# A change to a kernel

A Trainium2 kernel in raw Bass. Each change is traced through the code before it is run; then its result is given, and at the end why.

## The inputs

From the reference program:

~~~python
D_MODEL = 1024
BATCH = 1
SEQ = 256
DEPTH = 2
DEC_BATCH = 8
DEC_SEQ = 8
PAST_LEN = 1024
PAGE_SIZE = 128
N_A_LAYERS = DEPTH // 2
N_B_LAYERS = DEPTH - N_A_LAYERS
POOL_WINDOWS = (2, 4, 8, 16)
N_POOL_GROUPS = len(POOL_WINDOWS)
POOL_GROUP_DIM = D_MODEL // N_POOL_GROUPS
POOL_STATE = max(POOL_WINDOWS) - 1
N_HEADS = 16
HEAD_DIM = D_MODEL // N_HEADS
N_KV_HEADS = 4
HEADS_PER_KV = N_HEADS // N_KV_HEADS
CMP_BLOCK = 32
CMP_STRIDE = 16
CMP_HIDDEN = 2 * HEAD_DIM
SEL_BLOCK = 64
N_SEL = 16
WINDOW = 512
Q_BLOCK = 128
SEL_Q_BLOCK = 64
N_PAGED_SLOTS = 4
ROPE_THETA = 10000.0
SCALE = HEAD_DIM ** -0.5
N_GROUPS = 4
EXPERTS_PER_GROUP = 4
N_EXPERTS = N_GROUPS * EXPERTS_PER_GROUP
D_EXPERT = 512
TOP_K_INNER = 2
EPS = 1e-6
NEG = -1e30
TINY = 1e-30
BIG = 1e4
kernel_name = 'yoco_pool_nsa_hmoe_step'
~~~

The reference program's inputs, by name, type and shape:

~~~text
x_prompt: float32 [1, 256, 1024]
x_sample: float32 [8, 8, 1024]
state_pool: float32 [1, 8, 15, 1024]
cache_kv: float32 [80, 128, 4, 4, 64]
page_table: int32 [8, 8]
state_win: float32 [8, 512, 2, 4, 64]
norm_mix: float32 [2, 1024]
norm_ffn: float32 [2, 1024]
pool_w: float32 [1, 4, 256, 256]
pool_scale: float32 [1, 1024]
kv_norm: float32 [1024]
w_kv: float32 [1024, 1536]
k_norm: float32 [3, 64]
cmp_pe: float32 [2, 32, 64]
cmp_w1: float32 [2, 2048, 128]
cmp_b1: float32 [2, 128]
cmp_w2: float32 [2, 128, 64]
w_qg: float32 [1, 1024, 1072]
q_norm: float32 [1, 64]
w_o: float32 [1, 1024, 1024]
router_group: float32 [2, 1024, 4]
router_expert: float32 [2, 1024, 16]
w_gate_up: float32 [2, 16, 1024, 1024]
w_down: float32 [2, 16, 512, 1024]
~~~

## The kernel

This version passes the check below. Parts that the changes do not touch are left out, as marked.

~~~python
import math
from contextlib import ExitStack, contextmanager
import concourse.bass as bass
from concourse import mybir
F32 = mybir.dt.float32
F32R = mybir.dt.float32r
I32 = mybir.dt.int32
ALU = mybir.AluOpType
ACT = mybir.ActivationFunctionType
AX = mybir.AxisListType
P = 128
D = 1024
KD = D // P
SEQ, NSEQ, STEPS = 256, 8, 8
NEWTOK = NSEQ * STEPS
TOK = SEQ + NEWTOK
TILE_ROWS = (P, P, NEWTOK)
NT = len(TILE_ROWS)
PAST, PAGE = 1024, 128
NPAGE = PAST // PAGE
# ... lines 21 to 24 left out
GD = D // NPOOL
HD, NH, NKV = 64, 16, 4
HPG = NH // NKV
CHUNK = 16
HID = 2 * HD
NCP = SEQ // CHUNK - 1
# ... lines 31 to 36 left out
EPS = 1e-6
# ... lines 38 to 50 left out
class Map:
    WKV, WQG = 0, 12288
    HEADS = 20864
    KVROWS = HEADS + NT * 24 * HD
    WINROWS = KVROWS + NT * 4 * NKV * HD
    QROPE = 31248
    XT2 = 35344
    GAIN24 = XT2 + KD * TOK
    SQ = GAIN24 + 24 * HD
# ... lines 60 to 63 left out
    KTP = 8192
    KTN = KTP + 2 * 2 * SEQ
    VP = KTN + 2 * 2 * NEWTOK
    GS = VP + 2 * 2 * NKV * 3 * HD
# ... lines 68 to 73 left out
    CKT = BIAS + 4
    PRC = CKT + 2 * 64
    SQB = 18368
    PE = 45152
    VNEW = 18700
    SMALL = VNEW + NKV * HD
# ... lines 80 to 84 left out
    PC = CV + 2 * NKV * HD
    DIAG = PC + 2 * 64
# ... lines 87 to 92 stand in the diff
    PTC = HEADS
    PTP = PTC + 2 * NKV * P + NKV * HD
    PP = 25088
class Steps:
    def __init__(self, eng, sem, base=0):
        self.eng, self.sem, self.n, self.base = eng, sem, 0, base
    def add(self, ins):
        ins.then_inc(self.sem, 1)
        self.n += 1
        self.eng.wait_ge(self.sem, self.base + self.n)
def build(nc, I, O):
    with ExitStack() as ctx:
        def sb(name, shape, dtype=F32):
            return ctx.enter_context(nc.sbuf_tensor(name, shape, dtype))
        M = {}
# ... lines 108 to 110 left out
        M["stat"] = sb("row_stats", [P, 64])
        M["gates"] = sb("gates", [P, NT, 3 * NH])
# ... lines 113 to 116 left out
        M["ps"] = [ctx.enter_context(nc.psum_tensor(f"bank{i}", [P, 512], F32)) for i in range(8)]
# ... lines 118 to 149 left out
def new_sem(nc, M, name):
    M["sems"].append(nc.alloc_semaphore(name))
# ... lines 152 to 156 left out
def const(M, name, rows=P):
    table, at, w = CONST[name]
    return M[table][0:rows, at:at + w]
def row_sums(act, scratch, stat, src, summed, rooted, scaled):
    for i, rows in enumerate(TILE_ROWS):
# ... lines 162 to 166 left out
HIDDEN_FIRST = (2, 4, 6)
PROMPT_TILES = (1, 0)
def pool_operands(M):
    A, at = M["A"], 6 * D
# ... lines 171 to 174 left out
class Ahead:
# ... lines 176 to 178 left out
        at = lambda unit, n: words[:, unit * 2 * D:unit * 2 * D + n]
        self.W1 = at(self.FREE + 4, 4096).rearrange("p (k h i n) -> p k h i n", k=2, h=2, i=8)
        self.RAW = [at(u, 4096).rearrange("p (g k n) -> p g k n", g=NPAGE, k=2) for u in (self.FREE + 2, self.FREE)]
        self.last = at(self.FREE, 512).rearrange("p (k n) -> p k n", k=2)
        self.pages_in = new_sem(nc, M, "page_ids_landed")
        self.w_in = [new_sem(nc, M, f"ahead_weights_landed{k}") for k in range(2)]
        self.raw_in = [new_sem(nc, M, f"ahead_pages_landed{s}") for s in range(len(HIDDEN_FIRST))]
        self.odd_in = new_sem(nc, M, "ahead_odd_pages_landed")
        self.hidden, self.copied = new_sem(nc, M, "ahead_hidden_ready"), new_sem(nc, M, "ahead_hidden_copied")
        self.stored = new_sem(nc, M, "ahead_hidden_stored")
    def load_weights(self, sp, I, kind):
        sp.dma_start(self.W1[:, kind].rearrange("p h i n -> p (h i n)"), I["cmp_w1_rows"][kind]).then_inc(self.w_in[kind], 16)
    def load_pages(self, eng, I, M, s, pages, landed):
        for pg in pages:
            which = page_id(eng, I, M, HIDDEN_FIRST[s], pg, "pages_raw")
            eng.dma_start(self.RAW[s % 2][:, pg], I["pages_raw"][bass.ds(which, 1)].rearrange("a p n -> p (a n)"))\
                .then_inc(landed, 16)
    def hide(self, nc, pe, M, lo, hi):
        for q in range(lo, hi):
            s, kind, half, part = q // 8, q // 4 % 2, q // 2 % 2, q % 2
            if q % 4 == 0:
                if kind == 0:
                    pe.wait_ge(self.raw_in[s], 16 * (NPAGE if s else NPAGE // 2))
                    if s == 0:
                        pe.wait_ge(self.odd_in, 16 * (NPAGE // 2))
                if s == 0:
                    pe.wait_ge(self.w_in[kind], 16)
                else:
                    pe.wait_ge(self.copied, 2 * (s - 1) + kind + 1)
            n = NKV * NPAGE * (PAGE // CHUNK)
            at = M["ps"][6 + kind][:, 1 - half:1 - half + n].rearrange("p (g n c) -> p g n c", g=NKV, n=NPAGE)
            for i in range(4 * part, 4 * part + 4):
                rhs = self.RAW[s % 2][:, :, kind, i * 32:(i + 1) * 32].rearrange("p n (g c) -> p g n c", g=NKV)
                last = pe.matmul(at, self.W1[:, kind, half, i, :], rhs, start=(half + i == 0), stop=(half + i == 8),
                                 skip_group_check=True)
            if q % 4 == 3:
                last.then_inc(self.hidden, 1)
# ... lines 216 to 221 left out
def pool_mixer(nc, I, O, M):
    A, H, XT, ps, ahead = M["A"], M["H"], M["XT"], M["ps"], M["ahead"]
    gain, pscale, SP, PM, PW = pool_operands(M)
    XN = A[:, 2 * D:5 * D].rearrange("p (i n) -> p i n", i=NT)
    at = 6 * D + NPOOL * NPM + NPOOL * 2 * GD
    scratch, prod = XN[:, 0, :], A[:, at:at + D]
    stat = M["stat"]
    S = STATE * NSEQ
    with ExitStack() as ctx:
# ... lines 231 to 235 left out
        cleared, summed, scaled, rooted = sem("stats_cleared"), sem("pool_summed"), sem("pool_scaled"), sem("pool_rooted")
# ... lines 237 to 239 left out
        block = ctx.enter_context(nc.Block())
# ... lines 241 to 257 stand in the diff
            sp.dma_start(M["gT"][:, :, :], I["gainsT"]).then_inc(consts_in, 16)
            sp.dma_start(router_place(M).rearrange("p k n -> p (k n)"), I["router_rows"][0]).then_inc(consts_in, 16)
            ahead.load_pages(sp, I, M, 1, range(NPAGE), ahead.raw_in[1])
            sp.dma_start(O["new_pool_sample"][0, :, 0:STATE - STEPS, :],
                         I["state_pool"][0, :, STEPS:STATE, :]).then_inc(stored, 16)
            sp.wait_ge(xn_ready, NT)
            sp.dma_start(O["new_pool_prompt"][0, 0], XN[P - STATE:P, 1, :]).then_inc(stored, 16)
            for b in range(NSEQ):
                sp.dma_start(O["new_pool_sample"][0, b, STATE - STEPS:STATE, :],
                             XN[b * STEPS:(b + 1) * STEPS, 2, :]).then_inc(stored, 16)
# ... lines 268 to 272 left out
        def _(act):
# ... lines 274 to 287 left out
        def _(dve):
# ... lines 289 to 296 left out
            V.tensor_scalar(stat[:, 4:4 + NT], stat[:, 0:NT], 1.0 / D, EPS, ALU.mult, ALU.add).then_inc(scaled, 1)
            dve.wait_ge(rooted, 1)
# ... lines 299 to 304 left out
            for i, rows in enumerate(TILE_ROWS):
                for half in range(2):
                    dve.wait_ge(projected, 2 * i + half + 1)
                    cols = slice(half * 512, half * 512 + 512)
                    st.add(V.tensor_tensor(prod[0:rows, cols], ps[2 + (2 * i + half) % 4][0:rows, :],
                                           pscale[0:rows, cols], ALU.mult))
                    V.tensor_tensor(H[0:rows, i, cols], H[0:rows, i, cols], prod[0:rows, cols], ALU.add).then_inc(added, 1)
# ... lines 312 to 318 stand in the diff
                if c >= 2:
                    pe.wait_ge(mix_copied, c - 1)
                cs, g, bank = slice(c * P, c * P + P), c * P // GD, ps[c % 2]
                pe.matmul(bank[:, 0:SEQ], XN[:, 0, cs], PM[:, g, 0:SEQ], start=True, stop=False)
                pe.matmul(bank[:, 0:SEQ], XN[:, 1, cs], PM[:, g, SEQ:2 * SEQ], start=False, stop=True)
                pe.matmul(bank[:, SEQ:TOK], SP[0:S, cs], PM[0:S, g, 2 * SEQ:2 * SEQ + NEWTOK],
# ... lines 325 to 331 stand in the diff
                for half in range(2):
# ... lines 333 to 342 left out
def row_rstd(nc, dve, st, stat, summed, scaled, rooted, width):
    dve.wait_ge(summed, NT)
    nc.vector.tensor_scalar(stat[:, 4:4 + NT], stat[:, 0:NT], 1.0 / width, EPS, ALU.mult, ALU.add)\
        .then_inc(scaled, 1)
# ... lines 347 to 367 left out
def load_unit(sp, I, M, layer, n):
    pair, j = divmod(n, UNITS)
    if j < KD:
        e, at, src = 2 * pair + j // 4, 2 * P * (j % 4), I["w_gate_up"]
    else:
        e, at, src = 2 * pair + j % 2, 2 * P * ((j - KD) // 2), I["w_down"]
    sp.dma_start(M["ring"][:, n % RING], src[layer][e, at:at + 2 * P, :].rearrange("(a p) n -> p a n", p=P))\
        .then_inc(M["unit_in"][n % RING], 16)
def ffn(nc, I, O, M, layer):
    with ExitStack() as ctx:
        def sb(name, shape, dtype=F32):
            return ctx.enter_context(nc.sbuf_tensor(f"ffn{layer}_{name}", shape, dtype))
        R = {
# ... lines 381 to 391 left out
    H, XT, ps, stat, XP = M["H"], M["XT"], M["ps"], M["stat"], R["xp"]
# ... lines 393 to 395 left out
    ident, first, ahead = const(M, "ident"), const(M, "first"), M["ahead"]
# ... lines 397 to 399 left out
        summed, scaled, rooted, chain = sem("summed"), sem("scaled"), sem("rooted"), sem("chain")
        high, low, turned, by_dve, by_act = (sem("high_ready"), sem("low_ready"), sem("turned"), sem("copied_by_dve"),
                                             sem("copied_by_act"))
        columns, lt_ready = sem("logit_columns_ready"), sem("logit_columns_copied")
# ... lines 404 to 572 left out
    H, XP, stat, rows = M["H"], R["xp"], M["stat"], TILE_ROWS[i]
    if high is not None:
        dve.wait_ge(high, i + 1)
    dst = XP[0:rows, 1, i, :] if i < NT - 1 else XP[NEWTOK:P, 0, i, :]
# ... lines 577 to 579 left out
    at, T = [0], {}
# ... lines 581 to 598 left out
    V, T = nc.vector, router_tables(R)
    st = Steps(dve, chain)
# ... lines 601 to 641 left out
def moe(nc, I, O, M, R, layer):
    H, ps, XP, RW = M["H"], M["ps"], R["xp"], M["ring"]
    ident, slots = const(M, "ident"), const(M, "slots")
# ... lines 645 to 647 left out
    with ExitStack() as ctx:
        def sb(name, shape, dtype=F32):
# ... lines 650 to 678 left out
        listed, over_done, y_stored, comb, stat = (sem("over_listed"), sem("over_done"), sem("y_stored"), R["comb_over"],
                                                   M["stat"])
# ... lines 681 to 684 left out
        def over_list(eng, n, body, before=None, behind=None):
# ... lines 686 to 881 left out
        def _(act):
            A = nc.scalar
# ... lines 884 to 1011 left out
def view(M, at, *dims):
    n = 1
    for d in dims:
        n *= d
    names = "abcd"[:len(dims)]
    if at < Map.UPPER:
        assert at + n <= Map.UPPER
        v = M["arena"][:, KD * TOK + at:KD * TOK + at + n]
    else:
        v = M["A"][:, at - Map.UPPER:at - Map.UPPER + n]
    if len(dims) == 1:
        return v
    return v.rearrange(f"p ({' '.join(names)}) -> p {' '.join(names)}", **dict(zip(names, dims)))
def stage_attention(nc, I, O, M):
    M["weights_in"] = M["kv_in"] + [new_sem(nc, M, f"projection_weights_landed{c}") for c in range(2)]
    M["rows_stored"] = new_sem(nc, M, "projection_rows_stored")
    M["cmp_weights_in"], M["cmp_rows_in"] = new_sem(nc, M, "compression_weights_landed"), new_sem(nc, M, "chunk_rows_landed")
    M["cmp_small_in"] = new_sem(nc, M, "compression_small_landed")
    M["raw_in"] = [new_sem(nc, M, f"raw_pages_landed{s}") for s in range(2)]
    M["sequence_in"] = [new_sem(nc, M, f"sequence_landed{s}") for s in range(2)]
    project(nc, I, O, M)
    prompt = PromptHeads(nc, M)
    samples(nc, I, O, M, prompt)
    attend_prompt(nc, I, M, prompt)
def project(nc, I, O, M):
    XT, XT2, ps, stat = M["XT"], view(M, Map.XT2, KD, TOK), M["ps"], M["stat"]
    WKV, WQG = view(M, Map.WKV, 3, KD, 2 * NKV * HD), view(M, Map.WQG, KD, NH * HD + 3 * NH)
    H, gT, scratch = M["H"], M["gT"], view(M, Map.QROPE, D)
# ... lines 1040 to 1046 stand in the diff
    sin = const(M, "sin").rearrange("p (i d) -> p i d", i=NT)
    KW = NKV * HD
    chunks = [(XT2, WKV[:, 0], 0, 512), (XT2, WKV[:, 1], 0, 512), (XT2, WKV[:, 2], 0, 512),
              (XT, WQG, 0, 512), (XT, WQG, 512, 512), (XT, WQG, 1024, 3 * NH)]
    NC = len(chunks)
    orders = [range(NC)] * (NT - 1) + [(1, 2, 3, 4, 0, 5)]
# ... lines 1053 to 1059 stand in the diff
    KTP, KTN = view(M, Map.KTP, 4, SEQ), view(M, Map.KTN, 4, NEWTOK)
    VP, VNEW = view(M, Map.VP, 2, 2, NKV, 3 * HD), view(M, Map.VNEW, NKV * HD)
    GS, GL = view(M, Map.GS, 3, NSEQ), view(M, Map.GATEL, 3, NH, STEPS)
# ... lines 1063 to 1074 stand in the diff
        for which in range(2):
            for j in range(2):
                batches.append(([query_pair(which, i, j, h) for h in range(HPG)], P,
                                QT[which][:, j, :, i * P:(i + 1) * P]))
        batches.append(([key_pair(br, i, j) for br in range(2) for j in range(2)], P, KTP[:, :, i * P:(i + 1) * P]))
    for which in range(2):
        for j in range(2):
            batches.append(([query_pair(which, 2, j, h) for h in range(HPG)], NEWTOK, QS[which][:, j]))
    batches.append(([key_pair(br, 2, j) for br in range(2) for j in range(2)], NEWTOK, KTN))
    NB = len(batches)
    LATE = 10
    with ExitStack() as ctx:
        sem = lambda n: new_sem(nc, M, "proj_" + n)
        weights_in, gains_in = M["weights_in"], sem("gains_landed")
        product, copied, parts = sem("product_ready"), sem("product_copied"), sem("part_copied")
        squared, scaled, rooted = sem("squares_ready"), sem("mean_ready"), sem("root_ready")
        gained = sem("gains_entered")
        chain, roped, kv_stored, stored = sem("chain"), sem("rows_roped"), sem("prompt_rows_stored"), M["rows_stored"]
        turned, by_dve, by_act = sem("batch_turned"), sem("batch_copied_by_dve"), sem("batch_copied_by_act")
# ... lines 1094 to 1099 left out
        def _(sp):
# ... lines 1101 to 1104 left out
            for lo, hi, src in ((0, 4, I["k_norm"][1:2, :]), (4, 8, I["k_norm"][2:3, :]), (8, 24, I["q_norm"][0:1, :])):
                sp.dma_start(GAIN[:, lo:hi, :], src.unsqueeze(1).broadcast_to([1, hi - lo, HD])
                             .broadcast_to([P, hi - lo, HD])).then_inc(gains_in, 16)
# ... lines 1108 to 1111 left out
            sp.dma_start(O["new_win_sample"][:, 0:WIN - STEPS], I["state_win"][:, STEPS:WIN]).then_inc(stored, 16)
            W1 = view(M, Map.W1, 2, 2, 8, HID)
            CR = view(M, Map.CHUNKS, 2, 2 * NKV * HD)
            rows_of = O["new_kv_prompt"][0, :, 0:2].rearrange("(c i r) k g d -> i c r (k g d)", r=2, i=CHUNK // 2)
            for i in range(NT):
                if i == 2:
                    sp.wait_ge(kv_stored, 32)
                    for x in range(CHUNK // 2):
                        sp.dma_start(CR[x * (NCP + 1):(x + 1) * (NCP + 1)], rows_of[x]).then_inc(M["cmp_rows_in"], 16)
                    sp.wait_ge(turned, 1)
# ... lines 1122 to 1128 stand in the diff
                sp.dma_start(O["new_kv_prompt"][0, i * P:(i + 1) * P].rearrange("t s g d -> t (s g d)"),
                             KV[:, i, :]).then_inc(kv_stored, 16)
                sp.dma_start(O["new_win_prompt"][0, i * P:(i + 1) * P].rearrange("t s g d -> t (s g d)"),
                             WN[:, i, :]).then_inc(stored, 16)
        @block.tensor
        def _(pe):
            def turn_rows(i):
                rows = TILE_ROWS[i]
# ... lines 1137 to 1148 left out
            for i in range(NT - 1):
                for c in orders[i]:
# ... lines 1151 to 1163 left out
                    bank, _ = place(i, c)
# ... lines 1165 to 1169 left out
            for m in range(0, NC, 2):
                for k in range(KD):
                    for x in range(2):
                        T, W, at, w = chunks[orders[NT - 1][m + x]]
                        bank, r = place(NT - 1, m + x)
                        last = pe.matmul(bank[r, 0:w], T[:, k, SEQ:TOK], W[:, k, at:at + w], start=(k == 0), stop=(k == KD - 1))
                        if k == KD - 1:
                            last.then_inc(product, 1)
            for n, (srcs, w, dst) in enumerate(batches):
                if n == 0:
                    pe.wait_ge(copied, 2 * NC)
                    pe.wait_ge(roped, 2)
                if n == LATE:
                    pe.wait_ge(roped, 3)
                if 4 <= n < LATE + 4:
                    pe.wait_ge(by_act, n - 3)
# ... lines 1186 to 1192 stand in the diff
            for br in range(3):
                last = pe.matmul(ps[6][:, br * NSEQ:(br + 1) * NSEQ], GL[0:NEWTOK, br].rearrange("p h t -> p (h t)"),
                                 seqsel, start=True, stop=True)
            last.then_inc(gsum, 1)
        def copy_batch(n, on_act):
            srcs, w, dst = batches[n]
            src = ps[n % 4][:, 0:4 * w].rearrange("p (m t) -> p m t", m=4)
# ... lines 1200 to 1240 stand in the diff
                act.wait_ge(turned, n + 1)
                copy_batch(n, True).then_inc(by_act, 1)
        @block.vector
        def _(dve):
            V = nc.vector
            st = Steps(dve, chain)
            def copy_rows(m, T, gi, done):
                i, half = divmod(m, 2)
                rows = TILE_ROWS[i]
                dve.wait_ge(x_turned, m + 1)
                V.tensor_tensor(T[:, 4 * half:4 * half + 4, i * P:i * P + rows],
                                ps[4 + m % 4][:, 0:4 * rows].rearrange("p (k t) -> p k t", k=4),
                                gT[:, gi, 4 * half:4 * half + 4].unsqueeze(2).broadcast_to([P, 4, rows]), ALU.mult).then_inc(done, 1)
            for m in range(4):
                copy_rows(m, XT2, 3, kv_copied)
            row_rstd(nc, dve, st, stat, summed, mean, root, D)
            V.tensor_copy(stat[NEWTOK:P, 14:15], stat[0:NEWTOK, 14:15]).then_inc(scale_in, 1)
            for m in range(4):
                copy_rows(m, XT, 2, q_copied)
            for m in range(4, 2 * NT):
                copy_rows(m, XT2, 3, kv_copied)
# ... lines 1262 to 1294 stand in the diff
                                stepsel.unsqueeze(1).broadcast_to([NEWTOK, NH, STEPS]), ALU.mult).then_inc(gl, 1)
            for n in range(LATE, len(batches), 2):
                dve.wait_ge(turned, n + 1)
                copy_batch(n, False).then_inc(by_dve, 1)
# ... lines 1299 to 1305 stand in the diff
            nc.gpsimd.memset(view(M, Map.QBN, 4 * 2 * P), 0.0)
# ... lines 1307 to 1310 left out
            for i in range(2):
                nc.gpsimd.tensor_copy(VP[:, i, 0, :, HD:2 * HD], KV4[:, i, 3].rearrange("p (g d) -> p g d", g=NKV))
                nc.gpsimd.tensor_copy(VP[:, i, 1, :, HD:2 * HD], WN2[:, i, 1].rearrange("p (g d) -> p g d", g=NKV))
# ... lines 1314 to 1317 left out
HIDDEN_HERE = tuple(b for b in range(NSEQ) if b not in HIDDEN_FIRST)
def load_raw_pages(sp, I, M, b, n):
    RAW, s = view(M, Map.RAW[n], NPAGE, 2 * 256), n % 2
    for pg in range(NPAGE):
        which = page_id(sp, I, M, b, pg, "pages_raw")
        sp.dma_start(RAW[:, pg], I["pages_raw"][bass.ds(which, 1)].rearrange("a p n -> p (a n)")).then_inc(M["raw_in"][s], 16)
def load_sequence(sp, I, M, b, s):
# ... lines 1325 to 1329 left out
    for pg in range(NPAGE):
        which = page_id(sp, I, M, b, pg, "pages_sel")
        sp.dma_start(S[:, pg], I["pages_sel"][bass.ds(which, 1)].rearrange("a p n -> p (a n)")).then_inc(M["sequence_in"][s], 16)
def queries_of(nc, QS, QB, b, s, done):
    for par in range(2):
        half = slice(par * HD, (par + 1) * HD)
        for j in range(2):
            at = (2 * j + par) * HPG * STEPS
            dst = QB[half, s, j, at:at + HPG * STEPS].rearrange("p (h t) -> p h t", h=HPG)
            nc.gpsimd.tensor_copy(dst, QS[half, j, :, bass.ds(b * STEPS, STEPS)]).then_inc(done, 1)
def load_output_weights(sp, I, M, part):
    rows = I["w_o"][0].rearrange("(k p) n -> p k n", p=P)[:, 4 * part:4 * part + 4, :]
    sp.dma_start(view(M, Map.WO[4 * part], 4, D), rows).then_inc(M["wo_late" if part else "wo_in"], 16)
class PromptHeads:
    BANKS = (0, 1, 2, 7)
    def __init__(self, nc, M):
        self.nc, self.ps = nc, M["ps"]
        self.QR, self.KT = view(M, Map.QRT, 2, HPG, SEQ), view(M, Map.KTP, 2, 2, SEQ)
# ... lines 1348 to 1359 left out
    def scores(self, pe, u):
        t, heads = self.pairs[u]
# ... lines 1362 to 1370 left out
        t, heads = self.pairs[u]
        s, K = u % 2, P * (t + 1)
        V = self.nc.vector
# ... lines 1374 to 1385 left out
    def exps(self, act, u):
        t, heads = self.pairs[u]
        s, K = u % 2, P * (t + 1)
        act.wait_ge(self.negmax, u + 1)
        for x in range(2):
            for br in range(2):
                y = 2 * x + br
                pp = self.PP[:, (2 * u + x) % 4, br, 0:K]
                act.activation(pp, pp, ACT.Exp, bias=self.sm[:, s, y:y + 1], scale=SCALE,
                               accum_out=self.sm[:, s, 4 + y:5 + y]).then_inc(self.expd, 1)
def samples(nc, I, O, M, prompt):
    ps, OT = M["ps"], M["XT"]
# ... lines 1398 to 1400 left out
    KV, WN = view(M, Map.KVROWS, NT, 4 * NKV * HD), view(M, Map.WINROWS, NT, 2 * NKV * HD)
# ... lines 1402 to 1405 left out
    HIDB, GIVEN = view(M, Map.HIDB, 2, 256), view(M, Map.GIVEN, 2, 256)
    NB = NCS + 1
    SQ, RS, CKT, PRC = view(M, Map.SQB, 2, NB), view(M, Map.SQB + 128, 2, NB), view(M, Map.CKT, 2, NB), view(M, Map.PRC, NB)
    SCORE, KEY = view(M, Map.SQB + 256, NSB - 3), view(M, Map.SQB + 272, NSB - 3)
    CV, PC = view(M, Map.CV, 2, NKV * HD), view(M, Map.PC, 2, NB)
    GS, VNEW = view(M, Map.GS, 3, NSEQ), view(M, Map.VNEW, NKV * HD)
# ... lines 1412 to 1415 left out
    KTN = view(M, Map.KTN, 2, 2, NEWTOK)
# ... lines 1417 to 1425 left out
    ident, blockones, headsum, iota = const(M, "ident"), const(M, "blockones"), const(M, "headsum"), const(M, "iota")
    newmask, winmask = const(M, "newmask").rearrange("p (b t) -> p b t", b=NSEQ), const(M, "winmask")
    NBLK, NCH, GQ = NKV * NB, NCP + 1, HPG * STEPS
    NEWB, CSC, POOL, TURN, SUM = slice(0, P), slice(P, P + NB), slice(P + NB, 2 * P), slice(2 * P, 3 * P), slice(3 * P, 3 * P + HD)
    CKB, SSB, CVB = ps[7][:, 0:2 * NB], ps[7][:, 2 * NB:4 * NB], ps[7][0:NB, 4 * NB:4 * NB + NKV * HD]
    TILES = [(t * P, P, 0) for t in range(NPAGE)] + [(NEW, P, None)] + [(WCOL + t * P, P, 1) for t in range(WIN // P)]
    with ExitStack() as ctx:
# ... lines 1433 to 1439 left out
        raw_in, sequence_in, given_in = M["raw_in"], M["sequence_in"], sem("given_landed")
        hidden, gelu, ck, cv, cv_out = (sem("hidden_ready"), sem("gelu_ready"), sem("ck_ready"), sem("cv_ready"),
                                        sem("cv_copied"))
        squared, ss, mean, root, ckt = (sem("ck_squared"), sem("ck_summed"), sem("mean_ready"), sem("root_ready"),
# ... lines 1444 to 1449 left out
        scaled, turned, copied, summed, own = (sem("scales_ready"), sem("probs_turned"), sem("turned_copied"),
                                               sem("values_summed"), sem("own_values_copied"))
        pscore, pneg, pexp, pprob, pturned, pcopied = (sem("prompt_cmp_scores_ready"), sem("prompt_cmp_shifted"),
# ... lines 1453 to 1456 left out
        oturned, out, chain, cleared = sem("out_turned"), sem("out_copied"), sem("chain"), sem("mask_ends_cleared")
# ... lines 1458 to 1464 stand in the diff
            sp.dma_start(O["new_kv_sample"].rearrange("b t s g d -> (b t) (s g d)"),
# ... lines 1466 to 1472 stand in the diff
                sp.dma_start(GIVEN.rearrange("p k n -> p (k n)"), M["hidden_first"][s]).then_inc(given_in, 16)
# ... lines 1474 to 1477 left out
            sp.wait_ge(M["rows_stored"], 16 * (4 + NSEQ))
# ... lines 1479 to 1492 left out
        def _(pool):
# ... lines 1494 to 1504 left out
        def _(pe):
# ... lines 1506 to 1513 left out
            def hide_rows():
                pe.wait_ge(rcopied, 2)
                pe.wait_ge(placed, 2)
                for kind in range(2):
                    bank = ps[2 + kind][:, 0:(NKV + 1) * NCP].rearrange("p (g c) -> p g c", g=NKV + 1)
# ... lines 1519 to 1538 left out
            def hide(b, kind, half, lo, hi):
                bank, n = ps[5 + kind], HIDDEN_HERE.index(b)
                if half == 0 and lo == 0:
                    if kind == 0:
                        pe.wait_ge(raw_in[n % 2], 16 * NPAGE * (n // 2 + 1))
                    if n:
                        pe.wait_ge(gelu, 2 * HIDDEN_HERE[n - 1] + kind + 1)
                at = bank[:, 1 - half:1 - half + NBLK].rearrange("p (g n c) -> p g n c", g=NKV, n=NPAGE)
                for i in range(lo, hi):
                    rhs = RAW[n][:, :, kind, i * 32:(i + 1) * 32].rearrange("p n (g c) -> p g n c", g=NKV)
                    last = pe.matmul(at, W1[:, kind, half, i, :], rhs, start=(half + i == 0), stop=(half + i == 8),
                                     skip_group_check=True)
                if half == 1 and hi == 8:
                    last.then_inc(hidden, 1)
# ... lines 1553 to 1586 left out
            def scores(b):
# ... lines 1588 to 1597 left out
                for bank in range(2):
                    groups(ps[bank][:, :], lambda j: SEL[s][:, 4 * bank:4 * bank + 4, j * PAGE:(j + 1) * PAGE]).then_inc(score, 1)
# ... lines 1600 to 1605 left out
                groups(ps[3][:, NEWB], lambda j: KTN[:, :, j, :]).then_inc(score, 1)
            def turn(b, q):
# ... lines 1608 to 1616 stand in the diff
                for m, (at, w, br) in enumerate(TILES[4 * q:4 * q + 4]):
                    cols = slice(m * P, (m + 1) * P)
                    if br is None:
# ... lines 1620 to 1623 left out
                    else:
                        last = pe.matmul(turns[:, cols], PR[b % 2][:, at:at + w], DG[:, br, :], start=True, stop=True)
# ... lines 1626 to 1628 left out
            def values(b):
                s = b % 2
                pe.wait_ge(copied, 4 * b + 4)
# ... lines 1632 to 1736 left out
        def _(act):
            A = nc.scalar
# ... lines 1739 to 1748 left out
            def take_gelu(b):
                if b in HIDDEN_FIRST:
                    act.wait_ge(given_in, 16 * (HIDDEN_FIRST.index(b) + 1))
                for kind in range(2):
# ... lines 1753 to 1756 left out
                    src = ps[5 + kind][:, 1:NBLK + 1] if b in HIDDEN_HERE else GIVEN[:, kind]
# ... lines 1758 to 1791 left out
            act.wait_ge(M["rows_stored"], 16 * (4 + NSEQ))
            take_gelu(0)
            for i in ROUNDS[1:]:
# ... lines 1795 to 1797 left out
                if i == ROUNDS[-1]:
                    act.wait_ge(pneg, 1)
                    act.activation(PCM[:, :, :, 0:NCP], PCM[:, :, :, 0:NCP], ACT.Exp, scale=SCALE).then_inc(pexp, 1)
# ... lines 1801 to 1805 left out
                    square_root(i - 1)
# ... lines 1807 to 1818 stand in the diff
            for t in (1, 0):
# ... lines 1820 to 1822 left out
        def _(dve):
# ... lines 1824 to 1953 left out
                st.add(V.tensor_tensor(csm[:, 2], csm[:, 2], M["gates"][:, 0:2, 0:NH], ALU.mult))
# ... lines 1955 to 1988 left out
def attend_prompt(nc, I, M, prompt):
    ps, OT, H, gates = M["ps"], M["XT"], M["H"], M["gates"]
    VP = view(M, Map.VP, 2, 2, NKV, 3 * HD)
# ... lines 1992 to 1996 left out
    ident = const(M, "ident")
# ... lines 1998 to 2001 left out
    first, second = PROMPT_TILES
# ... lines 2003 to 2007 left out
        scaled, copied, summed, out, chain = (sem("scales_ready"), sem("turned_copied"), sem("values_summed"),
                                              sem("out_copied"), sem("chain"))
        product, shifted, added = sem("out_product_ready"), sem("out_product_shifted"), sem("out_product_added")
# ... lines 2011 to 2136 left out
            def add(src, tile, rows, half):
                hv = H[0:rows, tile, half * 512:(half + 1) * 512]
                V.tensor_tensor(hv, src, hv, ALU.add).then_inc(added, 1)
# ... lines 2140 to 2159 left out
def constant_tables():
# ... lines 2161 to 2165 left out
        table, at, w = CONST[name]
# ... lines 2167 to 2185 left out
    put("seqsel", (r[:, None] // STEPS) == np.arange(NSEQ)[None])
    put("first", np.tile(np.arange(NG, 0, -1), (P, 1)))
# ... lines 2188 to 2191 left out
    put("experts", np.tile(np.arange(NE), (P, 1)))
    half = HD // 2
# ... lines 2194 to 2200 stand in the diff
    return tables
def pooling_matrices():
    import numpy as np
    m = np.zeros((P, NPOOL, NPM), np.float32)
    for g, w in enumerate(POOL_WINDOWS):
        for t in range(SEQ):
            lo = max(t + 1 - w, 0)
            for s in range(lo, t + 1):
# ... lines 2209 to 2225 left out
def kernel(**inputs):
# ... lines 2227 to 2251 left out
    feed, I, O = {}, {}, {}
# ... lines 2253 to 2255 left out
        I[name] = nc.dram_tensor(f"in_{name}", a.shape, mybir.dt.from_np(a.dtype), kind="ExternalInput").ap()
    for name, shape in _OUTS:
        O[name] = nc.dram_tensor(f"out_{name}", shape, F32, kind="ExternalOutput").ap()
# ... lines 2259 to 2261 left out
~~~

## The check

Each version is built for the chip and then run in the instruction-level simulator with its race detector on. The run must end, and the outputs must be finite and agree with the reference within bounds. A version can fail by a data race, a semaphore race, a deadlock, NaN or inf, wrong values, a read of memory that it has not written, or a refusal by the build. The simulator fills memory that was never written with NaN and refuses most reads of bytes that still belong to an earlier tile.

## Change 1, to the kernel above

~~~diff
--- before.py
+++ after.py
@@ -87,6 +87,7 @@
     PT = DIAG + 2 * P
     PROW = (QBR + 512, PT + 14 * P)
     CHUNKS = 42512
+    GAIN12 = CHUNKS + 1024
     UPPER = 34384
     GIVEN = 44640
     WO = tuple(40528 + k * D for k in range(4)) + tuple(34384 + k * D for k in range(4))
@@ -241,17 +242,17 @@
         @block.sync
         def _(sp):
             sp.dma_start(M["pages"][:, :], I["page_ids"]).then_inc(ahead.pages_in, 16)
+            ahead.load_weights(sp, I, 0)
+            sp.wait_ge(ahead.pages_in, 16)
+            ahead.load_pages(sp, I, M, 0, range(0, NPAGE, 2), ahead.raw_in[0])
             for i, rows in enumerate(TILE_ROWS):
                 src = I["x_prompt"][0, i * P:(i + 1) * P, :] if i < 2 else \
                     I["x_sample"].rearrange("b t d -> (b t) d")
                 sp.dma_start(H[0:rows, i, :], src).then_inc(x_in[i], 16)
-            ahead.load_weights(sp, I, 0)
+            ahead.load_weights(sp, I, 1)
             sp.dma_start(gain, I["norm_mix"][0:1, :].broadcast_to([P, D])).then_inc(gain_in, 16)
-            sp.wait_ge(ahead.pages_in, 16)
-            ahead.load_pages(sp, I, M, 0, range(0, NPAGE, 2), ahead.raw_in[0])
             sp.dma_start(PM, I["pool_mats"]).then_inc(mats_in, 16)
             sp.dma_start(SP[0:S, :], I["state_pool"][0].rearrange("b r d -> (b r) d")).then_inc(mats_in, 16)
-            ahead.load_weights(sp, I, 1)
             sp.dma_start(PW, I["pool_w"][0].rearrange("g (k p) n -> p g k n", p=P)).then_inc(weights_in, 16)
             sp.dma_start(pscale, I["pool_scale"][0:1, :].broadcast_to([P, D])).then_inc(scale_in, 16)
             sp.dma_start(M["C"][:, :], I["consts"]).then_inc(consts_in, 16)
@@ -312,7 +313,7 @@
             dve.wait_ge(added, 2 * NT)
         @block.tensor
         def _(pe):
-            ahead.hide(nc, pe, M, 0, 4)
+            ahead.hide(nc, pe, M, 0, 6)
             pe.wait_ge(mats_in, 32)
             pe.wait_ge(xn_ready, NT)
             for c in range(KD):
@@ -325,7 +326,6 @@
                           start=True, stop=False)
                 pe.matmul(bank[:, SEQ:TOK], XN[0:NEWTOK, 2, cs], PM[0:NEWTOK, g, 2 * SEQ + NEWTOK:NPM],
                           start=False, stop=True).then_inc(mixed, 1)
-            ahead.hide(nc, pe, M, 4, 6)
             pe.wait_ge(weights_in, 16)
             pe.wait_ge(mix_copied, KD)
             for i, rows in enumerate(TILE_ROWS):
@@ -1040,7 +1040,8 @@
     HEADS = view(M, Map.HEADS, NT, 24, HD)
     KV, WN = view(M, Map.KVROWS, NT, 4 * NKV * HD), view(M, Map.WINROWS, NT, 2 * NKV * HD)
     QR = view(M, Map.QROPE, NT, NH, HD)
-    GAIN, SQ = view(M, Map.GAIN24, 24, HD), view(M, Map.SQ, 24, HD)
+    GAIN, GAIN12, SQ = view(M, Map.GAIN24, 24, HD), view(M, Map.GAIN12, 12, HD), view(M, Map.SQ, 24, HD)
+    LOW, UP = slice(0, NEWTOK), slice(NEWTOK, P)
     t1, t2 = view(M, Map.ROT, 24, HD // 2), view(M, Map.ROT + 24 * HD // 2, 24, HD // 2)
     gates = M["gates"]
     cos = const(M, "cos").rearrange("p (i d) -> p i d", i=NT)
@@ -1053,7 +1054,6 @@
     def place(i, m):
         n = i * NC + m
         return (ps[n % 8], slice(0, P)) if i < NT - 1 else (ps[4 + m // 2], slice(m % 2 * NEWTOK, m % 2 * NEWTOK + NEWTOK))
-    heads_from = [NC] * (NT - 1) + [4]
     KV4, WN2 = view(M, Map.KVROWS, NT, 4, NKV * HD), view(M, Map.WINROWS, NT, 2, NKV * HD)
     QT = [view(M, Map.QNT, 2, HPG, SEQ), view(M, Map.QRT, 2, HPG, SEQ)]
     QS = [view(M, Map.QSN, 2, HPG, NEWTOK), view(M, Map.QSR, 2, HPG, NEWTOK)]
@@ -1063,12 +1063,15 @@
     ident, stepsel, seqsel = const(M, "ident"), const(M, "stepsel", NEWTOK), const(M, "seqsel", NEWTOK)
     def query_pair(which, i, j, h):
         rows = TILE_ROWS[i]
+        if i == 2:
+            src, at = ((HEADS, 4), (QR, 0))[which]
+            return src[(LOW, UP)[j], i, at + 2 * h:at + 2 * h + 2, :].rearrange("p g d -> p (g d)")
         src, at = ((HEADS, 8), (QR, 0))[which]
         a = at + 2 * HPG * j + 2 * h
         return src[0:rows, i, a:a + 2, :].rearrange("p g d -> p (g d)")
     def key_pair(br, i, j):
         rows = TILE_ROWS[i]
-        src = KV4[0:rows, i, 2] if br == 0 else WN2[0:rows, i, 0]
+        src = KV4[0:rows, i, 2] if br == 0 else WN2[UP if i == 2 else slice(0, rows), i, 0]
         return src[:, j * P:(j + 1) * P]
     batches = []
     for i in range(2):
@@ -1122,7 +1125,7 @@
                     for kind in range(2):
                         sp.dma_start(W1[:, kind].rearrange("p h i n -> p (h i n)"), I["cmp_w1_rows"][kind])\
                             .then_inc(M["cmp_weights_in"], 16)
-                    sp.wait_ge(gained, NT)
+                    sp.wait_ge(gained, 5)
                     load_raw_pages(sp, I, M, 0, 0)
                     break
                 sp.wait_ge(roped, i + 1)
@@ -1186,7 +1189,9 @@
                 if n == LATE + 4:
                     pe.wait_ge(by_dve, 1)
                 for m, src in enumerate(srcs):
-                    last = pe.transpose(ps[n % 4][:, m * w:(m + 1) * w], src, ident[0:w, 0:w])
+                    up = n >= LATE and (n - LATE in (1, 3) or n - LATE == 4 and m >= 2)
+                    rows = UP if up else slice(0, w)
+                    last = pe.transpose(ps[n % 4][:, m * w:(m + 1) * w], src, ident[rows, rows])
                 last.then_inc(turned, 1)
             pe.wait_ge(gl, 3)
             pe.wait_ge(copied, NT * NC)
@@ -1200,41 +1205,53 @@
             return nc.scalar.copy(dst, src) if on_act else nc.vector.tensor_copy(dst, src)
         @block.scalar
         def _(act):
-            def square_heads(i, rows, flat):
-                act.wait_ge(copied, i * NC + heads_from[i])
-                act.wait_ge(parts, 2 * (i + 1))
+            def square_heads(i, heads):
+                act.wait_ge(copied, i * NC + (NC if i < 2 else 2))
+                act.wait_ge(parts, 2 * min(i + 1, 2))
                 if i:
                     act.wait_ge(scaled, i)
-                act.activation(SQ[0:rows].rearrange("p h d -> p (h d)"), flat, ACT.Square).then_inc(squared, 1)
+                act.activation(SQ[:, 0:heads].rearrange("p h d -> p (h d)"),
+                               HEADS[:, i, 0:heads].rearrange("p h d -> p (h d)"), ACT.Square).then_inc(squared, 1)
                 act.wait_ge(scaled, i + 1)
-                act.activation(stat[0:rows, 16:40], stat[0:rows, 40:64], ACT.Sqrt).then_inc(rooted, 1)
+                act.activation(stat[:, 16:16 + heads], stat[:, 40:40 + heads], ACT.Sqrt).then_inc(rooted, 1)
+            def by_group(rows):
+                return rows.rearrange("p (h g) d -> p g h d", g=2)
             for i, rows in enumerate(TILE_ROWS):
                 act.activation(scratch[0:rows, :], H[0:rows, i, :], ACT.Square, accum_out=stat[0:rows, i:i + 1]).then_inc(summed, 1)
                 act.wait_ge(summed, i + 1)
             act.wait_ge(mean, 1)
             act.activation(stat[:, 8:8 + NT], stat[:, 4:4 + NT], ACT.Sqrt).then_inc(root, 1)
             act.wait_ge(scale_in, 1)
-            for i, rows in enumerate(TILE_ROWS):
-                flat = HEADS[0:rows, i].rearrange("p h d -> p (h d)")
-                dests = [[(KV[0:rows, i, 0:512], 0)],
-                         [(flat[:, 0:KW], 0), (KV[0:rows, i, 3 * KW:4 * KW], KW)],
-                         [(flat[:, KW:2 * KW], 0), (WN[0:rows, i, KW:2 * KW], KW)],
-                         [(HEADS[0:rows, i, 8:16].rearrange("p (h g) d -> p g h d", g=2), 0)],
-                         [(HEADS[0:rows, i, 16:24].rearrange("p (h g) d -> p g h d", g=2), 0)],
-                         [(gates[0:rows, i, :], 0)]]
-                for m, c in enumerate(orders[i]):
-                    if m == heads_from[i]:
-                        square_heads(i, rows, flat)
-                    bank, r = place(i, m)
-                    act.wait_ge(product, i * NC + m + 1)
+            for i in range(2):
+                flat = HEADS[:, i].rearrange("p h d -> p (h d)")
+                dests = [[(KV[:, i, 0:512], 0)],
+                         [(flat[:, 0:KW], 0), (KV[:, i, 3 * KW:4 * KW], KW)],
+                         [(flat[:, KW:2 * KW], 0), (WN[:, i, KW:2 * KW], KW)],
+                         [(by_group(HEADS[:, i, 8:16]), 0)],
+                         [(by_group(HEADS[:, i, 16:24]), 0)],
+                         [(gates[:, i, :], 0)]]
+                for c in range(NC):
+                    bank, _ = place(i, c)
+                    act.wait_ge(product, i * NC + c + 1)
                     for last, (dst, at) in zip((len(dests[c]) == 1, True), dests[c]):
                         if len(dst.shape) == 4:
-                            src = bank[r, :].rearrange("p (g h d) -> p g h d", g=2, h=HPG)
+                            src = bank[:, :].rearrange("p (g h d) -> p g h d", g=2, h=HPG)
                         else:
-                            src = bank[r, at:at + dst.shape[1]]
-                        act.activation(dst, src, ACT.Copy, scale=stat[r, 12 + i:13 + i]).then_inc(copied if last else parts, 1)
-                if heads_from[i] == NC:
-                    square_heads(i, rows, flat)
+                            src = bank[:, at:at + dst.shape[1]]
+                        act.activation(dst, src, ACT.Copy, scale=stat[:, 12 + i:13 + i]).then_inc(copied if last else parts, 1)
+                square_heads(i, 24)
+            def copy_sample(dst, src, rows):
+                act.activation(dst, src, ACT.Copy, scale=stat[rows, 14:15]).then_inc(copied, 1)
+            act.wait_ge(product, 2 * NC + 2)
+            copy_sample(HEADS[:, 2, 0:4].rearrange("p h d -> p (h d)"), ps[4][:, 0:KW], slice(0, P))
+            act.wait_ge(product, 2 * NC + 4)
+            copy_sample(by_group(HEADS[:, 2, 4:12]), ps[5][:, :].rearrange("p (g h d) -> p g h d", g=2, h=HPG), slice(0, P))
+            square_heads(2, 12)
+            copy_sample(KV[LOW, 2, 3 * KW:4 * KW], ps[4][LOW, KW:2 * KW], LOW)
+            copy_sample(WN[UP, 2, KW:2 * KW], ps[4][UP, KW:2 * KW], UP)
+            act.wait_ge(product, 3 * NC)
+            copy_sample(KV[LOW, 2, 0:512], ps[6][LOW, :], LOW)
+            copy_sample(gates[LOW, 2, :], ps[6][UP, 0:3 * NH], UP)
             act.wait_ge(copied, NT * NC)
             act.activation(gates[:, :, :], gates[:, :, :], ACT.Sigmoid).then_inc(parts, 1)
             for n in list(range(LATE)) + list(range(LATE + 1, len(batches), 2)):
@@ -1262,33 +1279,41 @@
                 copy_rows(m, XT, 2, q_copied)
             dve.wait_ge(gains_in, 48)
             dve.wait_ge(consts_in, 16)
-            for i, rows in enumerate(TILE_ROWS):
-                r = slice(0, rows)
+            V.tensor_copy(GAIN12[LOW, 0:4], GAIN[LOW, 0:4]).then_inc(gained, 1)
+            V.tensor_copy(GAIN12[UP, 0:4], GAIN[UP, 4:8]).then_inc(gained, 1)
+            V.tensor_copy(GAIN12[:, 4:12], GAIN[:, 8:16]).then_inc(gained, 1)
+            for i in range(NT):
+                r, n = slice(0, P), 24 if i < 2 else 12
                 dve.wait_ge(squared, i + 1)
-                st.add(V.tensor_reduce(stat[r, 16:40], SQ[r], AX.X, ALU.add))
-                V.tensor_scalar(stat[r, 40:64], stat[r, 16:40], 1.0 / HD, EPS, ALU.mult, ALU.add).then_inc(scaled, 1)
+                st.add(V.tensor_reduce(stat[:, 16:16 + n], SQ[:, 0:n], AX.X, ALU.add))
+                V.tensor_scalar(stat[:, 40:40 + n], stat[:, 16:16 + n], 1.0 / HD, EPS, ALU.mult, ALU.add).then_inc(scaled, 1)
                 dve.wait_ge(rooted, i + 1)
-                st.add(V.reciprocal(stat[r, 40:64], stat[r, 16:40]))
-                x = HEADS[r, i]
-                st.add(V.tensor_tensor(x, x, stat[r, 40:64].unsqueeze(2).broadcast_to([rows, 24, HD]), ALU.mult))
-                V.tensor_tensor(x, x, GAIN[r], ALU.mult).then_inc(gained, 1)
-                dve.wait_ge(gained, i + 1)
+                st.add(V.reciprocal(stat[:, 40:40 + n], stat[:, 16:16 + n]))
+                x = HEADS[:, i, 0:n]
+                st.add(V.tensor_tensor(x, x, stat[:, 40:40 + n].unsqueeze(2).broadcast_to([P, n, HD]), ALU.mult))
+                dve.wait_ge(gained, 3)
+                V.tensor_tensor(x, x, GAIN if i < 2 else GAIN12, ALU.mult).then_inc(gained, 1)
+                dve.wait_ge(gained, i + 4)
                 x1, x2 = x[:, :, 0:HD // 2], x[:, :, HD // 2:HD]
-                c = cos[r, i].unsqueeze(1).broadcast_to([rows, 24, HD // 2])
-                s = sin[r, i].unsqueeze(1).broadcast_to([rows, 24, HD // 2])
-                dst = [(0, 4, KV[r, i, 2 * KW:3 * KW].rearrange("p (g d) -> p g d", g=NKV)),
-                       (4, 8, WN[r, i, 0:KW].rearrange("p (g d) -> p g d", g=NKV)), (8, 24, QR[r, i])]
+                c = cos[:, i].unsqueeze(1).broadcast_to([P, n, HD // 2])
+                s = sin[:, i].unsqueeze(1).broadcast_to([P, n, HD // 2])
+                if i < 2:
+                    dst = [(r, 0, 4, KV[:, i, 2 * KW:3 * KW].rearrange("p (g d) -> p g d", g=NKV)),
+                           (r, 4, 8, WN[:, i, 0:KW].rearrange("p (g d) -> p g d", g=NKV)), (r, 8, 24, QR[:, i])]
+                else:
+                    dst = [(LOW, 0, 4, KV[LOW, i, 2 * KW:3 * KW].rearrange("p (g d) -> p g d", g=NKV)),
+                           (UP, 0, 4, WN[UP, i, 0:KW].rearrange("p (g d) -> p g d", g=NKV)), (r, 4, 12, QR[:, i, 0:8])]
                 for lo, first, second, op in ((0, x1, x2, ALU.subtract), (HD // 2, x2, x1, ALU.add)):
-                    st.add(V.tensor_tensor(t1[r], first, c, ALU.mult))
-                    st.add(V.tensor_tensor(t2[r], second, s, ALU.mult))
-                    for m, (a, b, d) in enumerate(dst):
-                        ins = V.tensor_tensor(d[:, :, lo:lo + HD // 2], t1[r, a:b], t2[r, a:b], op)
+                    st.add(V.tensor_tensor(t1[:, 0:n], first, c, ALU.mult))
+                    st.add(V.tensor_tensor(t2[:, 0:n], second, s, ALU.mult))
+                    for m, (rows, a, b, d) in enumerate(dst):
+                        ins = V.tensor_tensor(d[:, :, lo:lo + HD // 2], t1[rows, a:b], t2[rows, a:b], op)
                         if lo and m == 2:
                             ins.then_inc(roped, 1)
                             dve.wait_ge(roped, i + 1)
                         else:
                             st.add(ins)
-            dve.wait_ge(parts, 2 * NT + 1)
+            dve.wait_ge(parts, 2 * NT - 1)
             for br in range(3):
                 V.tensor_tensor(GL[0:NEWTOK, br], gates[0:NEWTOK, 2, br * NH:(br + 1) * NH].unsqueeze(2)
                                 .broadcast_to([NEWTOK, NH, STEPS]),
@@ -1299,7 +1324,7 @@
             dve.wait_ge(gsum, 1)
             V.tensor_copy(GS, ps[6][:, 0:3 * NSEQ].rearrange("p (a b) -> p a b", a=3))
             V.tensor_copy(VNEW[0:NEWTOK], KV4[0:NEWTOK, 2, 3])
-            V.tensor_copy(VNEW[NEWTOK:P], WN2[0:NEWTOK, 2, 1])
+            V.tensor_copy(VNEW[UP], WN2[UP, 2, 1])
         @block.gpsimd
         def _(pool):
             pool.wait_ge(turned, 1)
@@ -1458,7 +1483,7 @@
         block = ctx.enter_context(nc.Block())
         ROUNDS = range(NSEQ + 2)
         def turn_bank(b, q):
-            return 5 if b == NSEQ - 1 and q % 2 else 4
+            return 6 if b >= NSEQ - 2 and q % 2 else 4
         @block.sync
         def _(sp):
             sp.dma_start(W2[:, :, HD:2 * HD], I["cmp_w2"].rearrange("k p n -> p k n")).then_inc(small_in, 16)
@@ -1466,7 +1491,7 @@
                          KV[0:NEWTOK, 2, :]).then_inc(M["rows_stored"], 16)
             for b in range(NSEQ):
                 sp.dma_start(O["new_win_sample"][b, WIN - STEPS:WIN].rearrange("t s g d -> t (s g d)"),
-                             WN[b * STEPS:(b + 1) * STEPS, 2, :]).then_inc(M["rows_stored"], 16)
+                             WN[NEWTOK + b * STEPS:NEWTOK + (b + 1) * STEPS, 2, :]).then_inc(M["rows_stored"], 16)
             def load_given(sp, s):
                 if s:
                     sp.wait_ge(gelu, 2 * HIDDEN_FIRST[s - 1] + 2)
@@ -1608,9 +1633,7 @@
                 turns = ps[turn_bank(b, q)]
                 if q == 0:
                     pe.wait_ge(scaled, b + 1)
-                if b == NSEQ - 1 and q == 1:
-                    pe.wait_ge(pneg, 1)
-                elif b == NSEQ - 1 and q:
+                if 4 * b + q > 4 * (NSEQ - 2):
                     pe.wait_ge(copied, 4 * b + q - 1)
                 elif 4 * b + q:
                     pe.wait_ge(copied, 4 * b + q)
@@ -1807,12 +1830,12 @@
                 if a:
                     copy_turned(i - 2, 1)
                     copy_turned(i - 2, 2)
-                if i == ROUNDS[-1]:
-                    prompt.exps(act, 0)
                 if c:
                     compressed_exp(i - 1)
                 if a:
                     copy_turned(i - 2, 3)
+                if i == ROUNDS[-1]:
+                    prompt.exps(act, 0)
                 if i < NSEQ:
                     take_gelu(i)
             act.wait_ge(summed, NSEQ - 1)
@@ -2194,7 +2217,7 @@
     inv = np.float32(1.0) / (np.float32(10000.0) ** (np.arange(half, dtype=np.float32) * np.float32(2.0 / HD)))
     pos = np.zeros((P, NT), np.float32)
     pos[:, 0], pos[:, 1] = p, p + P
-    pos[:NEWTOK, 2] = PAST + r % STEPS
+    pos[:, 2] = PAST + p % STEPS
     ang = (pos[:, :, None] * inv[None, None]).astype(np.float32)
     put("cos", np.cos(ang))
     put("sin", np.sin(ang))
~~~

### Trace

1. Hunks in order.
 - `Map.GAIN12 = CHUNKS + 1024`: a new 768-column place.
 - Pool-mixer `sync` queue: `load_weights(0)`, the `pages_in` wait and the even pages move ahead of the x loads; `load_weights(1)` moves earlier.
 - PE in the mixer: `hide(0, 6)` replaces `hide(0, 4)` plus a later `hide(4, 6)`; banks 6 and 7.
 - `project` views: `GAIN12`, `LOW`, `UP`; `heads_from` is gone.
 - `query_pair` and `key_pair`: sample operands on both partition halves.
 - SP: `gained` target 3 becomes 5.
 - PE transposes: `ident[rows, rows]`.
 - Act: sample copies unrolled, `copied` and `parts` recounted.
 - DVE: GAIN12 copies, 12-head sample pass, `parts` target 5.
 - `VNEW[UP]` source and the `new_win_sample` source move to the upper rows.
 - `turn_bank` uses bank 6 for b>=6; the `pneg` wait goes and the `copied` targets change.
 - `prompt.exps(act, 0)` moves behind `copy_turned(i - 2, 3)`.
 - `pos[:, 2]` fills 128 rows.

2. GAIN12 place. CHUNKS holds 2*512 = 1024 columns, 42512 to 43536, so GAIN12 is 43536 to 44304, below GIVEN at 44640. WO parts k=0..3 span 40528 to 44624 and do overlap. `load_output_weights` has no call in the printed part of `project`, and its call sites are left out. QBN, W1 and RAW offsets are left out too. No printed line puts another live buffer there during `project`.

3. Mixer queue. `load_pages` reads page ids through `page_id`, and `sp.wait_ge(ahead.pages_in, 16)` moved with it and still precedes it. PE `hide(0, 6)`: q=0 waits raw_in[0] 64, odd_in 64 and w_in[0]; q=4 waits w_in[1] 16. The second weight DMA is issued on SP after the x loads with no wait on PE, so no cycle forms. q=4,5 write bank 7; the mixer's matmuls use banks 0 and 1 and the products banks 2 to 5. PE keeps its own q order, so the start flag on bank 7 still comes first.

4. Are the `copied` and `parts` totals right? Tiles 0 and 1: 6 `copied` each = 12, and chunks 1 and 2 each give one `parts`, 4 in all. Sample: six `copy_sample` calls give 18 = `NT * NC`. `square_heads(2, 12)` waits for 14, which is 12 plus the two HEADS copies issued just before, and parts 2*min(3,2) = 4. The sigmoid makes parts 5, and DVE waits 2*3-1 = 5. All counts close.

5. Sample products. `orders[2]` is (1,2,3,4,0,5), so bank 4 holds c=1 low and c=2 high, bank 5 c=3 low and c=4 high, bank 6 c=0 low and c=5 high. `ps[4][:, 0:KW]` thus carries selection keys below and window keys above; the wait for 14 products covers both. `ps[5]` after 16 products: 2*4*64 = 512 columns match `by_group(HEADS[:, 2, 4:12])`. Scale `stat[UP, 14]` is filled by the DVE copy that increments `scale_in`, which Act awaits. Values go to `KV[LOW]` and `WN[UP]`; gates come from `ps[6][UP]` into LOW, which the old code also did through `bank[r, ...]`.

6. DVE pass. GAIN12 low takes heads 0:4 (k_norm 1), high takes 4:8 (k_norm 2), 4:12 takes q_norm; all three copies are awaited by `dve.wait_ge(gained, 3)`. The gain multiplies then make 4, 5, 6, and the waits are i+4. Every row of HEADS 0:12, SQ, cos and sin tile 2 is written: `PAST + p % STEPS` gives row 64+k the angle of row k. Act's second Square awaits scaled 1, so SQ has been reduced; tile 2 awaits scaled 2. The third destination `QR[:, i, 0:8]` takes t1 heads 4:12, and `m == 2` increments `roped` last. Both inputs of the UP operation start at partition 64, so the start-quadrant mismatch does not arise.

7. Can SP overwrite a gain too early? The raw load follows `gained` 5, the tile-1 multiply, the last read of GAIN24. XT2 plus GAIN24 is 2560+1536 = 4096 columns, exactly one raw load; if RAW[0] starts at XT2 it stops where SQ starts. XT2's last matmuls precede `turned` 1 on PE. RAW's offset is unseen, so this rests on a matching size.

8. Transposes. Five batches per tile make LATE = 10. n=11 and 13 are j=1, UP; n=14 has br 0 in m=0,1 and br 1 in m=2,3. The `up` expression matches. `ident[64:128, 64:128]` is an identity with partitions equal to the source's, giving [128, 64] at m*64. query_pair: LOW/UP at 4+2h or 0+2h matches the old 8+8j+2h. The values are right.

9. A row-tile question: at n=14, m=1 reads rows 0-63 and m=2 rows 64-127, both writing bank 2, all quadrants, with no wait between. The Trainium skill's PSUM page says different row tiles may not write one bank at once and that this raises a collision on silicon. So does this hold here? Both are 64-row operands at starts 0 and 64, so the hazard is real for hardware. They sit on one PE queue and write disjoint columns; a race detector that orders accesses by queue and semaphore sees completion in program order, which the TensorE page states for matmuls. Nothing printed shows that the simulator models row tiles. This stays an open risk.

10. Other readers of the moved rows. `VNEW[UP]` reads `WN2[UP, 2, 1]` after parts 5, which follows copied 18. The store loop reads `WN[64 + 8b : 72 + 8b, 2]`, ending at 128. Stores of tiles 0 and 1 are untouched. gsum enters bank 6 after copied 18, after Act's reads of it.

11. `turn_bank`. Indices 4b+q: 24 waits copied 24 (bank 4); 25 waits 24 (bank 6); 26 waits 25, bank 4's last copy being the 25th; 27 waits 26; 28 waits 27; 31 waits 30. Each is the count that frees the bank used two turns back. Does bank 6 still hold hidden rows of b=7? Act issues `take_gelu(7)` at the end of round 7, and turn(6) belongs to round 8, behind `scaled` 7. The PE wait that proves the gelu read finished before turn(6,1) lies in left-out lines. The removed `pneg` wait guarded bank 5, which turning no longer uses. Whether prompt compression uses bank 6 in the last round is not printed.

12. Moved exps: `copy_turned(7, 3)` needs turn(7,3), which needs copied 30 from Act's earlier copies. The printed PE lines ask for no `expd` there, so no cycle is visible.

13. Weighing. Counts, layouts, constants and new bytes all agree on the printed lines. The riskiest new accesses are the mixed row tiles at n=14, where only PE program order separates the writes, and bank 6 from b=6, whose free state is spaced by `copied` but otherwise rests on unseen lines. GAIN12's overlap with hidden buffers is third. No certain failure follows; the forecast is a pass, with a data race as the likeliest alternative.

Verdict before the run: it passes the check (chance of passing: 75 in 100).

### Result

The version failed with a data race.

~~~text
PsumBankConflict: PSUM bank conflict (core 0): PE WRITE(bank2) and the earlier PE WRITE(bank2) both use PSUM bank 2, partitions 0-31, and nothing orders them: the earlier instruction is PE instruction #1059 and engine PE is only synchronized with PE instructions through #1045. PSUM collision: two Tensor Engine matmuls from different row tiles (stationary operands at SBUF partitions 0 and 64, tiling mode 64x128) write the same PSUM bank quadrant (partitions 0-127 and 0-127) without ordering. The PE array runs different row tiles of one tiling mode concurrently; on trn2 this is NRT error 1004 (PSUM_COLLISION) at 4 or more fp32 columns per matmul and silently wrong sums at 1-2 columns.
Prior Instruction I-3252 :  PE Matmult out=[dt.float32@bank2_set+64:[[512, 128], [1, 64]]] in=[dt.float32@constants_set:[[488, 64], [1, 64]], dt.float32@arena_set+30720:[[36944, 64], [1, 128]]] start_tensor_calc=True stop_tensor_calc=True is_transpose=True tile_size=(64, 128) tile_position=(0, 0) 
Current Instruction I-3253 :  PE Matmult out=[dt.float32@bank2_set+128:[[512, 128], [1, 64]]] in=[dt.float32@constants_set+31296:[[488, 64], [1, 64]], dt.float32@arena_set+2396544:[[36944, 64], [1, 128]]] start_tensor_calc=True stop_tensor_calc=True is_transpose=True tile_size=(64, 128) tile_position=(64, 0) 
~~~

## Trying a fix

Step 9 found it: at n = 14, the prior transpose (m = 1, tile_position (0, 0)) and the current one (m = 2, tile_position (64, 0)) write bank2 unordered. `key_pair`'s `UP` rows set it off; a completion wait between them keeps one bank and `copy_batch`.

~~~diff
--- before.py
+++ after.py
@@ -1191,4 +1191,7 @@
                 for m, src in enumerate(srcs):
                     up = n >= LATE and (n - LATE in (1, 3) or n - LATE == 4 and m >= 2)
+                    if n == LATE + 4 and m == 2:
+                        last.then_inc(product, 1)
+                        pe.wait_ge(product, NT * NC + 1)
                     rows = UP if up else slice(0, w)
                     last = pe.transpose(ps[n % 4][:, m * w:(m + 1) * w], src, ident[rows, rows])
~~~

PE waits for m = 1 to complete before m = 2 starts, and m = 0 completes before m = 1. `product` stands at 18, so the target is 19; `by_act` 10, awaited at n = 13, already follows Act's last `product` wait, so the extra increment disturbs nothing. The other `UP` batches, 11 and 13, have a bank to themselves. A second fault may have been hidden: bank 6 in `turn_bank` and the GAIN12 place rest on left-out lines. Chance of passing: 80 in 100.

The patched version passed the check.

The run confirms the wait after m = 1; no chip ran the patched version. It cures the fault, keeps the whole change and gives up only the overlap of the two row tiles. "have a bank to themselves" is too strong: batches 3 and 7 used bank 3 and batches 1, 5 and 9 bank 1, copied out before batches 11 and 13 by the `by_act` waits. Twelve of the 18 increments of `product` stand in left-out lines; Act's waits up to `3 * NC` agree with that count. The GAIN12 and bank 6 hunks were not run alone.

## Why change 1 failed

The rule stands in the Trainium skill's PSUM page: different row tiles may not write one bank and quadrant at once, and software has to keep them apart. At 64 fp32 columns a chip would raise error 1004. Before the change `key_pair` read rows 0 to 63 for both branches, so all four transposes of batch 14 ran in one row tile and queue order was enough.

The trace in hindsight. Step 9 found the very pair, bank and quadrants, then discounted them to an open risk: "a race detector that orders accesses by queue and semaphore sees completion in program order". Starts and completions in program order do not prevent overlap. The Trainium skill's TensorE page shows matmuls on different row groups starting about 4 ns apart.

The step also argued that nothing printed shows the simulator modelling row tiles, although the check counts a data race as a failure and the hazard had just been called real for hardware.

Step 13 repeats the error by saying that "only PE program order separates the writes" and still forecasting a pass. Step 8's verdict, "The values are right", holds for the layout alone. The counts of steps 4 and 6 hold. Step 11's "the bank used two turns back" does not fit turn 24, whose count of 24 frees bank 4 from the turn just before; the wait targets it lists are the code's.

To carry over. When a change moves some operands of a PE batch to other partitions, list each matmul's stationary start partition and tiling mode beside its output bank; two different row tiles of one tiling mode writing one bank and quadrant need a wait or an explicit drain between them for the first to complete, since PE queue order is not enough.
